# Two-layer bidirectional gated delta-rule trunk with convolution branch and gated feed-forward

A Trainium2 kernel in Tile, and a series of changes to it. Each change is traced through the code, then its result is given.

The kernel runs two layers over 1040 columns, which are 16 leading columns and eight chunks of 128. `dense` multiplies weights and activations that are split into high and low float32r parts, accumulates three matmuls per k in a PSUM bank ("acc" unless `pool` is passed), evacuates the bank, and then pops one entry from each of `jobs`, `jobs2` and `jobs3`. Through those lists the chunk products, the row-length sums and the inversion of the triangular blocks in `Pd` are traced between the projections. A two-direction scan then reads the inverted blocks together with rows staged in DRAM, and an output projection and a feed-forward part follow. Waits follow from the order in which accesses to a tile are traced, slots are handed out per tag, and `after` adds ordering edges.

## The inputs

The reference program's inputs, by name, type and shape:

~~~text
x: float32 [1, 1024, 1024]
meta_tokens: float32 [16, 1024]
norm1_w: float32 [2, 1024]
w_in: float32 [2, 1024, 3600]
conv_qkv_w: float32 [2, 3, 1536]
a_log: float32 [2, 2, 4]
dt_bias: float32 [2, 2, 4]
dn_norm_w: float32 [2, 128]
sc_conv_w: float32 [2, 3, 512]
w_out: float32 [2, 1024, 1024]
norm2_w: float32 [2, 1024]
w_gate_up: float32 [2, 1024, 5632]
w_down: float32 [2, 2816, 1024]
final_norm_w: float32 [1024]
~~~

## The kernel

This version passes the check below. Parts that the changes do not touch are left out, as marked.

~~~python
from contextlib import ExitStack
import concourse.bass as bass
import concourse.tile as tile
from concourse import mybir
from concourse._compat import with_exitstack
F32 = mybir.dt.float32
F32R = mybir.dt.float32r
BF16 = mybir.dt.bfloat16
AF = mybir.ActivationFunctionType
ALU = mybir.AluOpType
DEPTH = 2
D = 1024
KT = 8
NMETA = 16
L = 1040
H = 4
HD = 128
FT = 22
EPS = 1e-6
WK = 4
BIG = 1e30
C_ID, C_UT, C_LT, C_NF, C_NB, C_SEL, C_SEL2, C_MISC = 0, 128, 256, 384, 512, 640, 656, 672
C_W = 673
P_L = 65
P_N1, P_N2, P_CV, P_SC, P_DN = 0, 8, 16, 52, 64
P_W = 2 * P_L + 8
FULL = [(0, 348), (348, 694), (694, 1040)]
TAIL = [(16, 528), (528, 1040)]
FIN = [(16, 528), (528, 784), (784, 1040)]
NF = 4
NP = (FT - NF) // 2
@with_exitstack
def trunk(ctx: ExitStack, tc: tile.TileContext, xT, w_in, w_ba, w_out, w_gu, w_dn,
          par_d, alog_d, dtb_d, cst_d, eye_d, out):
    nc = tc.nc
    sb = ctx.enter_context(tc.tile_pool(name="sb", bufs=1))
    wp = ctx.enter_context(tc.tile_pool(name="wp", bufs=3))
    dram = ctx.enter_context(tc.tile_pool(name="dram", bufs=1, space=bass.MemoryType.DRAM))
    psp = ctx.enter_context(tc.tile_pool(name="psp", bufs=2, space=bass.MemoryType.PSUM))
# ... lines 40 to 43 left out
    def big(tag, dt=F32):
        return sb.tile([128, 4, L], dt, tag=tag, name=nm(tag))
    def row(tag, dt=F32, bufs=1):
        return sb.tile([128, L], dt, tag=tag, bufs=bufs, name=nm(tag))
    def t2k(tag):
        return sb.tile([128, 4, 128], F32, tag="ck2", bufs=5, name=nm(tag))
    def c4k(tag="c"):
        return sb.tile([128, L], F32, tag="c", bufs=2, name=nm(tag))
    def bank(tag):
        return psp.tile([128, 512], F32, tag=tag, bufs={"acc": 3, "a": 1, "f": 2, "b": 2}[tag], name=nm("p" + tag))
    def pa():
        return bank("a")
    turn = [0]
    def pacc():
        return bank("acc")
# ... lines 59 to 62 left out
    def after(ins, prev):
        if prev is not None:
            tc.add_manual_dep(ins.ins, prev.ins.name, dep, reason="order")
        return ins
    def at_prio(p):
        tc.cur_priority = p
# ... lines 69 to 77 left out
    par = sb.tile([128, P_W], F32, name="par")
    dma(par, par_d)
    ones = sb.tile([128, 128], F32, name="ones")
    nc.vector.memset(ones, 1.0)
    epsc = sb.tile([128, 1], F32, name="epsc")
# ... lines 83 to 98 left out
    def wsplit(src, hi, lo, raw=None):
        kk = src.shape[1]
        if raw is None:
            raw = wp.tile([128, WK, 128], F32, tag="raw", bufs=2, name=nm("raw"))
# ... lines 103 to 105 left out
    def wload(src, nk):
        res = []
        step = min(nk, WK)
        for k0 in range(0, nk, step):
            kk = min(step, nk - k0)
            hi = wp.tile([128, WK, 128], F32R, tag="whi", name=nm("whi"))
            lo = wp.tile([128, WK, 128], F32R, tag="wlo", name=nm("wlo"))
            wsplit(src[:, k0:k0 + kk, :], hi[:, 0:kk, :], lo[:, 0:kk, :])
            for k in range(kk):
                res.append((hi[:, k, :], lo[:, k, :]))
        return res
    last_mm = [None]
    ends_ = []
    def dense(ws, xs, chunks, evac, pool=None, order=None):
        for (n0, n1) in chunks:
            n = n1 - n0
            ps = (pool or pacc)()
            K = len(xs)
            here = tc.cur_priority
            if mmp[0] is not None:
                at_prio(mmp[0])
            ks = order if order and n1 == L else range(K)
            for i, k in enumerate(ks):
                (wh, wl), (xh, xl) = ws[k], xs[k]
                mm(ps[:, :n], wh, xh[:, n0:n1], start=(i == 0), stop=False)
                mm(ps[:, :n], wh, xl[:, n0:n1], start=False, stop=False)
                last_mm[0] = mm(ps[:, :n], wl, xh[:, n0:n1], start=False, stop=(i == K - 1))
            ends_.append(last_mm[0])
            if mmp[0] is not None:
                mmp[0] = tc.cur_priority
                at_prio(here)
            here = tc.cur_priority
            if evp[0] is not None:
                at_prio(evp[0])
            evac(ps[:, :n], n0, n1)
            if evp[0] is not None:
                evp[0] = tc.cur_priority
                at_prio(here)
            for q in (jobs, jobs2, jobs3):
                f = q.pop(0) if q else None
                if f is not None:
                    f()
    def split_scaled(h, wcol, xh, xl):
        act(out=xh, in_=h, func=AF.Copy, scale=wcol)
        return stt(out=xl, in0=h, scalar=wcol, in1=xh.bitcast(F32), op0=ALU.mult, op1=ALU.subtract)
    def add_sq(h, ss, first, add=nc.vector.tensor_tensor, dve=False, prev=None):
        if first:
            after(act(out=ss, in_=h, func=AF.Square), prev)
# ... lines 154 to 161 left out
    def finish_rstd(ss, chunks):
        for j, (n0, n1) in enumerate(chunks):
# ... lines 164 to 167 left out
            nc.vector.reciprocal(out=ss[:, n0:n1], in_=ss[:, n0:n1])
    def finish_bc(ss, n0, n1, dst, ps=None, r=None):
        e = (n1 - n0) // 4
        sums = ps is None
# ... lines 172 to 182 left out
    S = [(("a0", "a1", "a2"), "a3"), (("b0", "b1", "b2"), "b3")]
    def new_x(tags):
        (t0, t1, t2), r = tags
        A, B, C = big(t0, F32R), big(t1, F32R), big(t2, F32R)
        R = [row(r, F32R, 3) for _ in range(3)] + [row(r + "f", F32R)]
# ... lines 188 to 197 left out
    def fetch(m0, m1, n0, n1):
        dma(h0[m0 // 4][:, m0 % 4:m0 % 4 + m1 - m0, n0:n1], xT[m0:m1, :, n0:n1].rearrange("k p n -> p k n"))
    def parts(k, n0, n1):
        split_scaled(hv[k][:, n0:n1], par[:, P_N1 + k:P_N1 + k + 1], x[k][0][:, n0:n1], x[k][1][:, n0:n1])
# ... lines 202 to 224 left out
    def first_sums():
# ... lines 226 to 233 left out
        finish_bc(ss, 0, L, dram.tile([4, 260], F32, name=nm("rsd")), fps)
    ident = sb.tile([128, 128], F32, name="ident")
    utri = sb.tile([128, 128], F32, name="utri")
    ltri = sb.tile([128, 128], F32, name="ltri")
    sel = sb.tile([128, 36], F32, name="sel")
    sel2 = sb.tile([128, 16], F32, name="sel2")
    misc = sb.tile([128, 1], F32, name="misc")
# ... lines 241 to 251 left out
    alog = sb.tile([128, 2, 8], F32, name="alog")
    dtb = sb.tile([128, 2, 8], F32, name="dtb")
# ... lines 254 to 256 left out
    for l in range(DEPTH):
        last = l == DEPTH - 1
        X, Y = S[l % 2], S[1 - l % 2]
# ... lines 260 to 262 left out
        base = tc.cur_priority
        o0 = 16 if last else 0
        ochunks = TAIL if last else FULL
        def inproj(i, evac, pool=None, chunks=FULL, order=None):
            ws = pre.pop(i) if i in pre else wload(w_in[l, i], KT)
            dense(ws, x, chunks, evac, pool, order)
        def to_row(t):
            def f(ps, n0, n1):
                tt(out=t[:, n0:n1], in0=ps, in1=rstd[:, n0:n1], op=ALU.mult)
            return f
        def to_row_late(t):
            def f(ps, n0, n1):
                nc.vector.tensor_copy(t[:, n0:n1], ps)
            return f
        def trow():
            return row(Y[1], F32, 3)
        def conv(src, dst, wc, prev=None):
            after(act(out=dst, in_=src, func=AF.Copy, scale=pcol(wc + 1)), prev)
            stt(out=dst[:, 1:L], in0=src[:, 0:L - 1], scalar=pcol(wc), in1=dst[:, 1:L], op0=ALU.mult, op1=ALU.add)
            stt(out=dst[:, 0:L - 1], in0=src[:, 1:L], scalar=pcol(wc + 2), in1=dst[:, 0:L - 1], op0=ALU.mult, op1=ALU.add)
        szd = dram.tile([4, 128, L], F32, name=nm("szd"))
        yd = dram.tile([4, 128, L], F32, name=nm("yd"))
        vkd = dram.tile([9, 128, 2, 512], F32, name=nm("vkd"))
        aqd = dram.tile([9, 2, 128, 512], F32, name=nm("aqd"))
        gd = dram.tile([72, 128], F32, name=nm("gd"))
        rnd = dram.tile([8, L], F32, name=nm("rnd"))
        od = dram.tile([9, 128, 512], F32, name=nm("od"))
        hd = dram.tile([KT, 128, L], F32, name=nm("hd"))
        m0d = dram.tile([2, 2, 4, 16, 16], F32, name=nm("m0d"))
        rsd = [dram.tile([4, 260], F32, name=nm("rsd")) for _ in range(2)]
        off = sb.tile([128, 2, 128], F32, tag="off", name=nm("off"))
# ... lines 294 to 310 left out
        def gates():
            tt(out=bat, in0=bat, in1=rstd, op=ALU.mult)
            ps = bank("b")
            for c in range(9):
                s0 = 0 if c == 0 else 16 + 128 * (c - 1)
                mm(ps[:, c * 16:(c + 1) * 16], bat[:, s0:s0 + 128], sel2, start=True, stop=True)
            def small(n):
                return sb.tile([128, 2, 9, 4], F32, tag=n, name=nm(n))
            def fl(t):
                return t.rearrange("p a b c -> p (a b c)")
            g, negG, nGb, negE, gl, bkd = (small(n) for n in ("g", "negG", "nGb", "negE", "gl", "bkd"))
            scr = gt[:, 1, :]
            sv = [scr[:, 144 * i:144 * i + 144] for i in range(4)]
            psv = ps[:, 0:144].rearrange("p (c q e) -> p c q e", c=9, q=2)
            for d in range(2):
                tt(out=sv[0][:, 36 * d:36 * d + 36].rearrange("p (c h) -> p c h", c=9), in0=psv[:, :, 1, 4 * d:4 * d + 4],
                   in1=dtb[:, l, 4 * d:4 * d + 4].unsqueeze(1).to_broadcast([128, 9, 4]), op=ALU.add)
                ts(out=sv[0][:, 72 + 36 * d:108 + 36 * d].rearrange("p (c h) -> p c h", c=9), in0=psv[:, :, 0, 4 * d:4 * d + 4], scalar1=-1.0, scalar2=None, op0=ALU.mult)
            act(out=sv[1], in_=sv[0], func=AF.Abs)
            act(out=sv[1], in_=sv[1], func=AF.Exp, scale=-1.0)
            ts(out=sv[2], in0=sv[1], scalar1=2.0, scalar2=None, op0=ALU.add)
            nc.vector.reciprocal(out=sv[2], in_=sv[2])
            tt(out=sv[1], in0=sv[1], in1=sv[2], op=ALU.mult)
            tt(out=sv[2], in0=sv[1], in1=sv[1], op=ALU.mult)
            ts(out=sv[3], in0=sv[2], scalar1=1.0 / 17.0, scalar2=None, op0=ALU.mult)
            for q in (15, 13, 11, 9, 7, 5, 3):
                stt(out=sv[3], in0=sv[3], scalar=1.0 / q, in1=sv[2], op0=ALU.add, op1=ALU.mult)
            stt(out=sv[3], in0=sv[3], scalar=1.0, in1=sv[1], op0=ALU.add, op1=ALU.mult)
            ts(out=sv[0], in0=sv[0], scalar1=0.0, scalar2=None, op0=ALU.max)
            stt(out=sv[0], in0=sv[3], scalar=2.0, in1=sv[0], op0=ALU.mult, op1=ALU.add)
            nA = scr[:, 600:608]
            act(out=nA, in_=alog[:, l, :], func=AF.Exp)
            ts(out=nA, in0=nA, scalar1=-1.0, scalar2=None, op0=ALU.mult)
            for d in range(2):
                tt(out=g[:, d], in0=sv[0][:, 36 * d:36 * d + 36].rearrange("p (c h) -> p c h", c=9),
                   in1=nA[:, 4 * d:4 * d + 4].unsqueeze(1).to_broadcast([128, 9, 4]), op=ALU.mult)
                ts(out=g[:, d, 0, :], in0=g[:, d, 0, :], scalar1=mask16, scalar2=None, op0=ALU.mult)
            psG = bank("b")
            for d in range(2):
                mm(psG[:, 36 * d:36 * d + 36], (utri, ltri)[d], fl(g)[:, 36 * d:36 * d + 36], start=True, stop=True)
            mm(psG[:, 72:144], ones, fl(g), start=True, stop=True)
            ts(out=fl(negG), in0=psG[:, 0:72], scalar1=-1.0, scalar2=None, op0=ALU.mult)
            psT = bank("b")
            nc.tensor.transpose(psT[0:72, 0:128], fl(negG), ident)
            grows = gt[0:72, 2, 0:128]
            nc.vector.tensor_copy(grows, psT[0:72, 0:128])
            dma(gd, grows)
            tt(out=fl(nGb), in0=fl(negG), in1=sv[0][:, 72:144], op=ALU.subtract)
            act(out=fl(negE), in_=psG[:, 0:72], func=AF.Exp)
            ts(out=fl(negE), in0=fl(negE), scalar1=-1.0, scalar2=None, op0=ALU.mult)
            tt(out=fl(bkd), in0=psG[:, 72:144], in1=fl(nGb), op=ALU.add)
            act(out=fl(bkd), in_=fl(bkd), func=AF.Exp)
            act(out=fl(gl), in_=psG[:, 72:144], func=AF.Exp)
            m0_col(0, bkd[:, 0, 0, :])
            if not last:
                m0_col(1, negE[:, 1, 0, :])
            return g, negG, nGb, negE, gl, bkd
        kq = {"q": big(Y[0][1]), "k": big(Y[0][0])}
        QT, KTt = kq["q"], kq["k"]
        def normalise(dst, l2, r):
            r4 = row(Y[1] + "f")[:, 0:260]
            act(out=r4, in_=l2[:, 0:260], func=AF.Sqrt, scale=1.0, bias=epsc)
            nc.vector.reciprocal(out=r4, in_=r4)
            for h in range(H):
                qdma(rnd[r + h].rearrange("(a c) -> a c", a=4), r4.rearrange("(a b) c -> a b c", b=32)[:, h, :])
            for h in range(H):
                bc = c4k("bc")
                qdma(bc, rnd[r + h].partition_broadcast(128))
                tt(out=dst[:, h, :], in0=dst[:, h, :], in1=bc, op=ALU.mult)
        def k_out(c, prev):
            n = 16 if c == 0 else 128
            s0 = 0 if c == 0 else 16 + 128 * (c - 1)
            ps = pa()
            for h in range(H):
                after(nc.tensor.transpose(ps[:, h * 128:(h + 1) * 128], KTt[:, h, s0:s0 + 128], ident), prev if h == 0 else None)
            n = max(n, 32)
            kt = t2k("kt")
            act(out=kt[0:n].rearrange("p a b -> p (a b)"), in_=ps[0:n], func=AF.Copy)
            adma(vkd[c, 0:n, 1, :], kt[0:n].rearrange("p a b -> p (a b)"))
        at0 = [sb.tile([128, 32], F32, tag=f"at0{d}", name=nm("at0")) for d in range(2)]
        Z0 = [sb.tile([128, 32], F32, tag=f"Z0{d}", name=nm("Z0")) for d in range(2)]
        m0 = sb.tile([128, 3], F32, tag="m0", name=nm("m0"))
        ex = sb.tile([128, 128], F32, tag="ex", name=nm("ex"))
# ... lines 394 to 397 left out
        def pack(to, src):
            for h in range(H):
                dma(to[32 * h:32 * h + 16, :], src[h])
        def m0_col(i, src):
            for h in range(H):
                act(out=m0[32 * h:32 * h + 16, i:i + 1], in_=src[0:16, h:h + 1], func=AF.Copy)
        dirs0 = [0] if last else [0, 1]
        dtd = dram.tile([9, 2, 128, 512], F32, name=nm("dtd"))
        Pd, Pv = [], []
        def span(c):
            return (16, 0) if c == 0 else (128, 16 + 128 * (c - 1))
        ptm = []
        metas = []
        def chunk_g(c):
            if not Pd:
                Pd.extend(sb.tile([128, 4 * L], F32, tag=f"P{d}", name=nm("P")) for d in range(2))
                Pv.extend(p[:, 0:4096].rearrange("p (q i) -> p q i", i=128) for p in Pd)
                p_ = sb.tile([128, 4 * L], F32, tag=Y[0][2], name=nm("ptm"))
                ptm.extend(p_[:, 512 * i:512 * i + 512].rearrange("p (h i) -> p h i", h=4) for i in range(8))
            n, s0 = span(c)
            for d in (dirs0 if c == 0 else (0, 1)):
                gr = ptm[(2 * c + d) % 8]
                adma(gr[0:n, :, 0:n], gd[36 * d + 4 * c:36 * d + 4 * c + 4, 0:n].partition_broadcast(n))
                for h in range(H):
                    stt(out=gr[0:n, h, 0:n], in0=gr[0:n, h, 0:n], scalar=nGb[0:n, d, c, h:h + 1], in1=off[0:n, d, 0:n], op0=ALU.subtract, op1=ALU.add)
                act(out=gr[0:n, :, 0:n], in_=gr[0:n, :, 0:n], func=AF.Exp, scale=-1.0)
                if c > 0 or not last:
                    adma(dtd[c, d].rearrange("p (h i) -> p h i", h=4)[0:n, :, 0:n], gr[0:n, :, 0:n])
        def chunk_p(c):
            n, s0 = span(c)
            kk = bank("b").rearrange("p (h i) -> p h i", h=4)
            for h in range(H):
                end = mm(kk[:, h, 0:n], KTt[:, h, s0:s0 + 128], KTt[:, h, s0:s0 + n], start=True, stop=True)
                if h == 0:
                    after(end, last_mm[0])
            k_out(c, end)
            for d in (dirs0 if c == 0 else (0, 1)):
                gr = ptm[(2 * c + d) % 8]
                P0 = t2k("p0")[0:16, :, 0:16] if c == 0 else None
                dst = P0 if c == 0 else Pv[d][:, 4 * c - 4:4 * c, :]
                tt(out=dst, in0=kk[0:n, :, 0:n], in1=gr[0:n, :, 0:n], op=ALU.mult)
                if c == 0:
                    dma(m0d[d, 0].rearrange("h j i -> j h i"), P0)
                    def meta(d=d):
                        mt = t2k("mt").rearrange("p a b -> p (a b)")[0:4].rearrange("p (w a b) -> p w a b", w=2, a=16)
                        Wm, Zm = mt[:, 0], mt[:, 1]
                        Tm = t2k("mt").rearrange("p a b -> p (a b)")[0:4, 0:256].rearrange("p (a b) -> p a b", a=16)
                        dma(Wm, m0d[d, 0])
                        dma(Zm, eye_d[0:4, :, :][:, 0:16, 0:16])
                        for s in (range(15, 0, -1) if d == 0 else range(0, 15)):
                            r0, r1, a0, a1 = (0, s, s, 16) if d == 0 else (s + 1, 16, 0, s + 1)
                            sh = [4, r1 - r0, a1 - a0]
                            ptt(out=Tm[:, r0:r1, a0:a1], in0=Wm[:, r0:r1, s:s + 1].to_broadcast(sh), in1=Zm[:, s:s + 1, a0:a1].to_broadcast(sh), op=ALU.mult)
                            ptt(out=Zm[:, r0:r1, a0:a1], in0=Zm[:, r0:r1, a0:a1], in1=Tm[:, r0:r1, a0:a1], op=ALU.subtract)
                        dma(m0d[d, 1], Zm)
                        pack(Z0[d][:, 0:16], m0d[d, 1])
                    metas.append(meta)
            if c in (0, 5) and metas:
                metas.pop(0)()
# ... lines 457 to 464 left out
        def chunk_a(c):
            if c == 0:
                return None if last else chunk_a0()
            n, s0 = span(c)
            qk = bank("b").rearrange("p (h i) -> p h i", h=4)
            low(lambda: [mm(qk[0:n, h, 0:n], KTt[:, h, s0:s0 + n], QT[:, h, s0:s0 + n], start=True, stop=True) for h in range(H)])
            for d in (0, 1):
                dt_ = t2k("dt")
                adma(dt_[0:n, :, 0:n], dtd[c, d].rearrange("p (h i) -> p h i", h=4)[0:n, :, 0:n])
                tt(out=dt_, in0=qk[0:n, :, 0:n], in1=dt_[0:n, :, 0:n], op=ALU.mult)
                dma(aqd[c, d], dt_.rearrange("p a b -> p (a b)"))
        B = [slice(32 * b, 32 * b + 32) for b in range(4)]
        inv = {}
        def sub_start():
            tile_ = big(Y[0][2]).rearrange("p a b -> p (a b)")
            inv["W"], inv["X"] = tile_[:, 0:2048], tile_[:, 2048:4096]
            W, Xi = (inv[n].rearrange("p (d a b) -> p d a b", d=2, a=32) for n in "WX")
            dg = [c4k("x")[:, 0:1024].rearrange("p (a b) -> p a b", a=32) for _ in range(2)]
            for d in range(2):
                dma(Xi[:, d], eye_d)
                for b in range(4):
                    act(out=dg[d][B[b]], in_=Pv[d][B[b], :, B[b]], func=AF.Copy)
                nc.vector.transpose(out=W[:, d] if d == 0 else W[:, d].rearrange("p r c -> p c r"), in_=dg[d].rearrange("p q i -> p i q"))
        def substitute():
            W, Xi = (inv[n].rearrange("p (d a b) -> p d a b", d=2, a=32) for n in "WX")
            Tm = c4k("Tm")
            for j in range(0, 31):
                sh = [128, 2, 31 - j, j + 1]
                t = Tm[:, 0:2 * sh[2] * sh[3]].rearrange("p (d a b) -> p d a b", d=2, a=sh[2])
                tt(out=t, in0=W[:, :, j + 1:32, j:j + 1].to_broadcast(sh), in1=Xi[:, :, j:j + 1, 0:j + 1].to_broadcast(sh), op=ALU.mult)
                tt(out=Xi[:, :, j + 1:32, 0:j + 1], in0=Xi[:, :, j + 1:32, 0:j + 1], in1=t, op=ALU.subtract)
        def invert():
            Xi = inv["X"].rearrange("p (d a b) -> p d a b", d=2, a=32)
            XB = [c4k("e")[:, 0:1024].rearrange("p (q c) -> p q c", q=32) for _ in range(2)]
            ZB = inv["W"].rearrange("p (d q i) -> p d q i", d=2, q=32)
            for d in range(2):
                rows, cols = (Xi[:, d], Xi[:, d].rearrange("p i c -> p c i"))[::1 - 2 * d]
                nc.vector.transpose(out=XB[d].rearrange("p q c -> p c q"), in_=cols)
                nc.vector.transpose(out=ZB[:, d].rearrange("p q i -> p i q"), in_=rows)
                for b in range(4):
                    act(out=Pv[d][B[b], :, B[b]], in_=ZB[B[b], d], func=AF.Copy)
            pairs = [(0, 0, 1), (0, 2, 3), (1, 3, 2), (1, 1, 0)]
            XF = inv["W"].rearrange("p (q c) -> p q c", q=32)
            QS = inv["X"][:, 0:1024].rearrange("p (q c) -> p q c", q=32)
            XS = inv["X"].rearrange("p (q c) -> p q c", q=32)
            for d, f, s in (pairs[0], pairs[2]):
                fo, so = 32 * (f % 2), 32 * (s % 2)
                nc.vector.tensor_copy(XF[B[f], :, fo:fo + 32], XB[d][B[f]])
                nc.vector.tensor_copy(XF[B[s], :, so:so + 32], XB[d][B[s]])
                nc.vector.memset(XF[B[f], :, so:so + 32], 0.0)
            halves = [slice(0, 16), slice(16, 32)]
            H64 = [slice(0, 64), slice(64, 128)]
            kw = dict(start=True, stop=True, skip_group_check=True)
            def view(t, c):
                return t.rearrange("p (q c) -> p q c", c=c)
            banks_ = {}
            def first(part):
                if part == 0:
                    banks_["1"] = [view(bank("f"), 32) for _ in halves]
                pss = banks_["1"]
                def turn(q):
                    out = []
                    for i in range(2):
                        out += [mm(pss[i][B[s ^ 2 * i], q, :], Pv[d][B[f], 16 * i + q, B[s]], XB[d][B[f], 16 * i + q, :], **kw) for (d, f, s) in pairs]
                    return out
                low(lambda: [turn(q) for q in range(8 * part, 8 * part + 8)][0][0], True)
                if part == 1:
                    act(out=QS[:, halves[0], :], in_=pss[0], func=AF.Copy, scale=-1.0)
                    act(out=QS[H64[0], halves[1], :], in_=pss[1][H64[1]], func=AF.Copy, scale=-1.0)
                    act(out=QS[H64[1], halves[1], :], in_=pss[1][H64[0]], func=AF.Copy, scale=-1.0)
            def second_third(qs, part):
                if part == 0:
                    banks_["2"] = [view(bank(t), 32) for t in "bf"]
                ps2, ps3 = banks_["2"]
                def turn(q):
                    out = [mm(ps2[B[f], q - qs.start, :], QS[B[s], q, :], Pv[d][B[s], q, B[s]], **kw) for (d, f, s) in pairs]
                    return out + [mm(ps3[B[s], q - qs.start, :], Pv[d][B[s], q, B[s]], QS[B[s], q, :], **kw) for (d, f, s) in (pairs[0], pairs[2])]
                low(lambda: [turn(q) for q in range(qs.start + 8 * part, qs.start + 8 * part + 8)][0][0], True)
                if part == 0:
                    return
                for d, f, s in (pairs[0], pairs[2]):
                    fo = 32 * (f % 2)
                    nc.vector.tensor_copy(XF[B[s], qs, fo:fo + 32], ps3[B[s]])
                for i, (d, f, s) in enumerate(pairs):
                    if i % 2:
                        act(out=Pv[d][B[f], qs, B[s]], in_=ps2[B[f]], func=AF.Copy)
                    else:
                        nc.vector.tensor_copy(Pv[d][B[f], qs, B[s]], ps2[B[f]])
            eights = [slice(8 * i, 8 * i + 8) for i in range(4)]
            def fourth():
                pss = [view(bank("fb"[i % 2]), 64) for i in range(4)]
                def turns(i):
                    out = []
                    for q in range(8):
                        for j in (i, i + 1):
                            for d in range(2):
                                F_, S_ = H64[d], H64[1 - d]
# ... lines 562 to 570 left out
            def fifth():
                pss = [view(bank("fb"[i % 2]), 64) for i in range(4)]
                def turns(i):
                    out = []
                    for q in range(8):
                        for j in (i, i + 1):
                            for d in range(2):
                                F_, S_ = H64[d], H64[1 - d]
# ... lines 579 to 581 left out
                for j in range(4):
                    for d in range(2):
                        F_, S_ = H64[d], H64[1 - d]
                        to, ps = Pv[d][F_, eights[j], S_], pss[j][F_ if j % 2 == 0 else S_]
                        if d == 0:
                            act(out=to, in_=ps, func=AF.Copy)
                        else:
                            nc.vector.tensor_copy(to, ps)
            return ([lambda i=i: first(i) for i in range(2)] + [None] + [lambda qs=qs, i=i: second_third(qs, i) for qs in halves for i in range(2)]
                    + [None, fourth, None, fifth])
        l2s = {}
        def sums(which, q, sq_):
            if which not in l2s:
                l2s[which] = bank("f")
            for j, (n0, n1) in enumerate([(260 * j, 260 * j + 260) for j in range(4)]):
                one = mm(l2s[which][32 * j:32 * j + 32, :n1 - n0], sel[:, 3 - q:35 - q], sq_[:, n0:n1], start=(q == 0), stop=(q == 3), skip_group_check=True)
                if j == 0:
                    after(one, last_mm[0])
            if q == 3 and which == "k":
                normalise(KTt, l2s["k"], 4)
            elif q == 3:
                query_lengths(l2s["q"])
        def query_lengths(l2):
# ... lines 605 to 610 left out
            for h in range(H):
                qdma(rows[9 * h:9 * h + 1, 0:16], rnd[h:h + 1, 0:16])
                qdma(rows[9 * h + 1:9 * h + 9, :], rnd[h, 16:L].rearrange("(c p) -> c p", p=128))
            def turn():
                ps = pa()
                low(lambda: nc.tensor.transpose(ps[:, 0:128], rows, ident))
                ts(out=g[:, 0].rearrange("p c h -> p h c"), in0=ps[:, 0:36].rearrange("p (h c) -> p h c", h=4), scalar1=HD * EPS, scalar2=HD * EPS * EPS, op0=ALU.mult, op1=ALU.add)
                if not last:
                    m0_col(2, g[:, 0, 0, :])
            jobs.append(turn)
        def lengths(which, q, row_, buf):
            act(out=row_, in_=row_, func=AF.Silu)
            act(out=buf, in_=row_, func=AF.Square)
            jobs.append(lambda: sums(which, q, buf))
# ... lines 625 to 638 left out
        for pos, i in enumerate(seq):
# ... lines 640 to 649 left out
            if late:
                tt(out=t, in0=t, in1=rstd, op=ALU.mult)
            dst = (QT if i < 4 else KTt)[:, hh, :]
            if l == 0 and pos == 0:
                pre[seq[2]] = wload(w_in[l, seq[2]], KT)
            conv(t, dst, P_CV + 3 * i, whi_done[0] if l == 0 and pos == 0 else None)
            if i >= 4:
                lengths("k", hh, dst, t)
            if pos == 2:
                g, negG, nGb, negE, gl, bkd = gates()
            nxt = seq[pos + 1] if pos < 7 else 8
            if nxt not in pre and pos + 1 >= len(opened):
                pre[nxt] = wload(w_in[l, nxt], KT)
            if pos == 3:
                jobs2.extend([None, lambda: chunk_g(0)])
                jobs2.extend([lambda c=c: (chunk_p(c), chunk_g(c + 1)) for c in range(8)] + [lambda: chunk_p(8)])
        for hh in range(4):
            lengths("q", hh, QT[:, hh, :], c4k("sq"))
        qs_ = jobs[-4:]
        del jobs[-4:]
        jobs.extend([None, None, None, lambda: [f() for f in qs_]])
        sub_start()
        substitute()
        mmp[0] = base + 1000000
        def z_tile(m):
            t = trow()
            inproj(12 + m, to_row(t), chunks=ochunks)
            t = t[:, o0:L]
            act(out=t, in_=t, func=AF.Silu)
            ts(out=t, in0=t, scalar1=pcol(P_DN), scalar2=None, op0=ALU.mult)
            dma(szd[m][:, o0:L], t)
        def low(f, hold=False):
            here = tc.cur_priority
            at_prio(mmp[0])
            one = f()
            if hold:
                after(one, last_mm[0])
            mmp[0] = tc.cur_priority
            at_prio(here)
# ... lines 689 to 706 left out
        for i in range(4):
# ... lines 708 to 711 left out
            act(out=v, in_=v, func=AF.Silu)
            jobs.extend([lambda i=i, v=v, c0=c0: v_store(i, v, c0) for c0 in (0, 1, 5)])
        def sc_tile(i):
            t0 = trow()
            inproj(16 + 3 * i, to_row(t0))
            tt(out=t0, in0=t0, in1=rstd, op=ALU.mult)
            def times(t):
                def f(ps, n0, n1):
                    tt(out=t[:, n0:n1], in0=ps, in1=t[:, n0:n1], op=ALU.mult)
                return f
            inproj(17 + 3 * i, times(t0))
            t2 = trow()
            conv(t0, t2, P_SC + 3 * i)
            if i < 3:
                t1 = trow()
                inproj(18 + 3 * i, to_row(t1), chunks=ochunks)
                tt(out=t2[:, o0:L], in0=t2[:, o0:L], in1=t1[:, o0:L], op=ALU.mult)
                dma(yd[i][:, o0:L], t2[:, o0:L])
            else:
                tt(out=t2, in0=t2, in1=rstd, op=ALU.mult)
                inproj(18 + 3 * i, times(t2), chunks=ochunks, order=(4, 5, 6, 7, 0, 1, 2, 3))
            return t2
        y3 = None
        for j, q in enumerate((4, 5, 0, 6, 7, 1, 2, 3)):
            lov[0] = j < 2
            if j == 1:
                jobs2.extend([lambda c=c: chunk_a(c) for c in ca])
            if j == 1:
                jobs3.extend([None] * 10 + invert())
            if q < 4:
                y3 = sc_tile(q)
            else:
                z_tile(q - 4)
        mmp[0] = None
        evp[0] = None
        assert not (jobs or jobs2 or jobs3)
        top = tc.cur_priority
        rec = sb.tile([128, 4 * L], F32, tag=Y[0][2], name=nm("rec"))
        O = QT
# ... lines 751 to 756 left out
        done = set()
        read = {}
        def v4(t, p=128):
            return t[0:p].rearrange("p (h e) -> p h e", h=4)
        ready, ends = [{}, {}], [None, None]
        def scan_step(d, c, first, final, tied=False, behind=None):
            n, s0 = 128, 16 + 128 * (c - 1)
            base = d * 2048
            V, K, A, sz = (rec[:, base + 512 * i:base + 512 * i + 512].rearrange("p (h e) -> p h e", h=4) for i in range(4))
            dma(V[0:n].rearrange("p h e -> p (h e)"), vkd[c, 0:n, 0, :])
            if not final:
                dma(K[0:n].rearrange("p h e -> p (h e)"), vkd[c, 0:n, 1, :])
            dma(A.rearrange("p h e -> p (h e)"), aqd[c, d])
            Zs = [Pv[d][:, (c - 1) * 4 + h, :] for h in range(4)]
            As = [A[:, h, :] for h in range(4)]
            b0, b1 = (v4(t) for t in bk[d])
            opened = [None]
            def group(ph):
                opened[0] = ph
            def gm(*args, **kw):
                one = mm(*args, **kw)
                if opened[0] is not None and tied:
                    after(one, ready[1 - d].get(opened[0]) if tied == 1 else ends[1 - d])
                if opened[0] == "A":
                    after(one, behind)
                opened[0] = None
                ends[d] = one
                return one
# ... lines 785 to 788 left out
            else:
                ks = b0
                group("A")
                for h in range(H):
                    gm(ks[0:n, h, :], KTt[:, h, s0:s0 + n], St[d][:, h, :], start=True, stop=True)
                r = vn
                for h in range(H):
                    ready[d]["B"] = stt(out=r[0:n, h, :], in0=ks[0:n, h, :], scalar=negE[0:n, d, c, h:h + 1], in1=V[0:n, h, :], op0=ALU.mult, op1=ALU.add)
            qs = None
            if not first:
                qs = qso[d]
                for h in range(H):
                    gm(b1[0:n, h, :], QT[:, h, s0:s0 + n], St[d][:, h, :], start=True, stop=True)
                for h in range(H):
                    act(out=qs[0:n, h, :], in_=b1[0:n, h, :], func=AF.Copy, scale=negE[0:n, d, c, h:h + 1])
            yield
            vr = b1
            group("B")
            for h in range(H):
                gm(vr[0:n, h, :], Zs[h], r[0:n, h, :], start=True, stop=True)
            for h in range(H):
                if not final:
                    ready[d]["C"] = act(out=vs[0:n, h, :], in_=vr[0:n, h, :], func=AF.Copy, scale=bkd[0:n, d, c, h:h + 1])
            ready[d]["C"] = read[d, c] = act(out=vn[0:n], in_=vr[0:n], func=AF.Copy)
            yield
            group("C")
            if not final:
                su = b0
                for h in range(H):
                    gm(su[:, h, :], K[0:n, h, :], vs[0:n, h, :], start=True, stop=True)
            po = b1
            for h in range(H):
                gm(po[0:n, h, :], As[h], vn[0:n, h, :], start=True, stop=True, skip_group_check=True)
            if not final:
                for h in range(H):
                    if first:
                        ready[d]["A"] = nc.vector.tensor_copy(St[d][:, h, :], su[:, h, :])
                    else:
                        ready[d]["A"] = stt(out=St[d][:, h, :], in0=St[d][:, h, :], scalar=gl[:, d, c, h:h + 1], in1=su[:, h, :], op0=ALU.mult, op1=ALU.add)
            pof = po.rearrange("p h e -> p (h e)")
            if c not in done:
                done.add(c)
# ... lines 831 to 835 left out
            else:
                finalize(c, n, s0, pof, qs, sz)
        def meta_step(d, tied=False, behind=None):
            base = d * 2048
            V, K = (rec[:, base + 512 * i:base + 512 * i + 128] for i in range(2))
            dma(V, vkd[0, 0:32, 0, :].rearrange("t (h e) -> h t e", h=4))
            b0, b1 = bk[d]
            vv = vvs[d]
            vn, qs = vv[:, 0:128], qso[d].rearrange("p h e -> p (h e)")[:, 0:128]
            P = [slice(32 * h, 32 * h + 32) for h in range(H)]
            J = [slice(32 * h, 32 * h + 16) for h in range(H)]
            def heads(ps, lhs, rhs, ph=None, start=True, stop=True):
                for h in range(H):
                    one = mm(ps[P[h], 0:128], lhs(h), rhs(h), start=start, stop=stop, skip_group_check=True)
                    if h == 0 and ph and tied:
                        after(one, ready[1 - d].get(ph) if tied == 1 else ends[1 - d])
                    if h == 0 and ph == "A":
                        after(one, behind)
                ends[d] = one
# ... lines 855 to 887 left out
            st = sb.tile([128, 4], F32, tag="st", bufs=2, name=nm("st"))[:, 0:1]
# ... lines 889 to 895 left out
        def finalize(c, n, s0, pof, qs, sz):
# ... lines 897 to 904 left out
            st = sb.tile([128, 4], F32, tag="st", bufs=2, name=nm("st"))
# ... lines 906 to 934 left out
        chunks = ochunks
        hb = [big(X[0][0]), big(X[0][1])]
        hr = [hb[m // 4][:, m % 4, :] for m in range(KT)]
        t0 = o0
        yh = big(X[0][2], F32R)
        ys, yt = [], []
        for i in range(4):
            t = trow() if i < 2 else (hb[1][:, i, :] if last else big("P1")[:, 0, :]) if i < 3 else y3
            if i < 3:
                dma(t[:, t0:L], yd[i][:, t0:L])
            yt.append(t)
            ys.append((yh[:, i, :], row(X[1], F32R, 3) if i < 3 else row(X[1] + "f", F32R)))
        for j, (n0, n1) in enumerate(chunks):
            for t, (hi, lo) in zip(yt, ys):
                after(act(out=hi[:, n0:n1], in_=t[:, n0:n1], func=AF.Copy), read.get((1, 2)) if j and not last else None)
                tt(out=lo[:, n0:n1], in0=t[:, n0:n1], in1=hi[:, n0:n1].bitcast(F32), op=ALU.subtract)
        def add_h(m, then=None):
            def f(ps, n0, n1):
                tt(out=hr[m][:, n0:n1], in0=ps, in1=hr[m][:, n0:n1], op=ALU.add)
                if then is not None:
                    then(n0, n1)
            return f
        def next_norm(m, xm, wcol, ss):
            def f(n0, n1):
                split_scaled(hr[m][:, n0:n1], wcol, xm[0][:, n0:n1], xm[1][:, n0:n1])
                add_sq(hr[m][:, n0:n1], ss[:, n0:n1], m == 0)
# ... lines 961 to 965 left out
        oh, ol = (sb.tile([128, 4, L], F32R, tag=f"P{d}", name=nm("o")) for d in range(2))
        E = (L - o0) // 4
        NB = 2 * E
# ... lines 969 to 1008 left out
        ad = dram.tile([FT, 128, L], F32, name=nm("ad"))
        ring = [None]
        wn = [0]
        def wslot(early=False):
            i = 0 if early else wn[0] % 7
            wn[0] += not early
            if i in (0, 2, 4):
                return tuple(wp.tile([128, WK, 128], F32R, tag=t, name=nm(t)) for t in ("whi", "wlo"))
# ... lines 1017 to 1019 left out
            return ring[0][:, j], ring[0][:, j + 1]
        def w_op(src, early=False):
            hi, lo = wslot(early)
            n = src.shape[1]
# ... lines 1024 to 1031 left out
        CW = E if E * 4 > 1024 else NB
        NJ = NB // CW
        def prod(ps, w, t, j, first, stop=True, prev=None):
            nk = w[0].shape[1]
            for k in range(nk):
# ... lines 1037 to 1044 left out
        def raw4(tag):
            if tag == "raw":
                return wp.tile([128, WK, 128], F32, tag="raw", bufs=2, name=nm("raw"))
            return t2k("rw")
        def part(t, z, j):
            v = half(t[:, o0:L], z)
            return v[:, j, :] if NJ == 2 else v
# ... lines 1052 to 1054 left out
        def pin(ps):
            return loc(ps, 0)
        NE = 5
        early, bks0 = {}, {}
        turn_e = [None]
        EARLY = [(0, 0), (1, 0), (0, 1), (1, 1), (2, 0), (3, 0), (2, 1), (3, 1), (4, 0), (4, 1)]
        ew = {}
        def early_weights(i):
            f, q = EARLY[i]
            A = raw4("raw")
# ... lines 1065 to 1074 left out
        npar = sb.tile([128, 4], F32, tag="npar", name=nm("npar"))
        ts(out=npar, in0=par[:, l * P_L + P_N2:l * P_L + P_N2 + 4], scalar1=-1.0, scalar2=None, op0=ALU.mult)
        X0, X1 = hb
        T = {}
# ... lines 1079 to 1128 left out
        SEVEN = ("P5", "P2", "P3", "P1", "P6", "P7", "P4") if last else ("P5", "P3", "P2", "P1", "P6", "P7", "P4")
        BH = {"P2": (1, 0), "P3": (1, 1), "P1": (0, 0), "P7": (0, 0), "P4": (1, 0)}
        NBK = NP // 3
        UNITS = [(p, b, m) for p in SEVEN for b in range(NBK) for m in range(4)]
        td = dram.tile([NP, 128, NB], F32, name=nm("td"))
# ... lines 1134 to 1158 left out
        def s_sum(which, n):
            S = s_raw(n)
# ... lines 1161 to 1164 left out
        def s_under(f):
            adds = []
            for i, n in enumerate({18: range(0, 4), 19: range(4, 8), 20: (8, 9), 21: (10, 11)}.get(f, ())):
                S = s_raw(n)
# ... lines 1169 to 1182 left out
        def w_unit(u):
# ... lines 1184 to 1186 left out
            if i in (0, 4, 6):
                hi, lo = (wp.tile([128, WK, 128], F32R, tag=t, name=nm(t)).rearrange("p a b -> p (a b)")[:, 0:384] for t in ("whi", "wlo"))
# ... lines 1189 to 1242 left out
        LEAD = 5
# ... lines 1244 to 1270 left out
        TB, us, rows, gate = {}, [], [], []
        def halves(t, n):
            return t[:, 0:n], t[:, n:2 * n]
        def quarter(k, j):
# ... lines 1275 to 1312 left out
        for f in range(FT):
# ... lines 1314 to 1320 left out
            W = {}
# ... lines 1322 to 1375 left out
            def block():
                P = [pbank(), ps["c", 1] if NJ == 2 else pbank(), ps["c", 0]]
                A, (B, C, D) = kw, bw
                def bp(b, w, k, t, first=False):
                    wh, wl = (v[:, k:k + 2, :] for v in w)
                    for i in range(2):
# ... lines 1382 to 1484 left out
        TO = {"P2": (0, 0, ALU.add), "P1": (0, 0, ALU.add), "P5": (1, 1, ALU.add), "P3": (0, 1, ALU.add),
              "P6": (0, 1, ALU.add), "P7": (1, 1, ALU.add), "P4": (1, 0, ALU.add)}
        FIRST = {"P2": (0, 0), "P5": (1, 1), "P3": (0, 1), "P7": (1, 0)}
# ... lines 1488 to 1532 left out
        else:
# ... lines 1534 to 1551 left out
            for (n0, n1) in FIN:
                e = (n1 - n0) // 4
                sv = ss[:, n0:n1]
                ps = bank("a")
                def summed(v, first, end):
                    for j in range(4):
                        mm(ps[32 * j:32 * j + 32, 0:e], ones[:, 0:32], v[:, e * j:e * j + e], start=first, stop=end, skip_group_check=True)
# ... lines 1559 to 1580 left out
_NAMES = ["xT", "w_in", "w_ba", "w_out", "w_gu", "w_dn", "par", "alog", "dtb", "cst", "eye"]
# ... lines 1582 to 1627 left out
def kernel(**inputs):
# ... lines 1629 to 1634 left out
    for name in _NAMES:
        arrays[f"in_{name}"] = lay[name]
        args.append(nc.dram_tensor(f"in_{name}", lay[name].shape, mybir.dt.from_np(lay[name].dtype), kind="ExternalInput").ap())
    args.append(nc.dram_tensor("out_0", (8, 128, 1024), F32, kind="ExternalOutput").ap())
# ... lines 1639 to 1644 left out
~~~

## The check

Each version is built for the chip and then run in the instruction-level simulator with its race detector on. The run must end, and the outputs must be finite and agree with the reference within bounds. A version can fail by a data race (a PSUM bank conflict among them), a semaphore race, a deadlock, NaN or inf, wrong values, a read of memory that it has not written, or a refusal by the build. The simulator fills memory that was never written with NaN and refuses most reads of bytes that still belong to an earlier tile. Tile gives a tile its slot at its first write; tiles of one tag take their slots in the order in which the code first writes them, while other ready work may be reordered; a deadlock over slots is found when the kernel is built.

## Change 1, to the kernel above

~~~diff
--- before.py
+++ after.py
@@ -517,31 +517,23 @@
             kw = dict(start=True, stop=True, skip_group_check=True)
             def view(t, c):
                 return t.rearrange("p (q c) -> p q c", c=c)
-            banks_ = {}
-            def first(part):
-                if part == 0:
-                    banks_["1"] = [view(bank("f"), 32) for _ in halves]
-                pss = banks_["1"]
+            def first():
+                pss = [view(bank("f"), 32) for _ in halves]
                 def turn(q):
                     out = []
                     for i in range(2):
                         out += [mm(pss[i][B[s ^ 2 * i], q, :], Pv[d][B[f], 16 * i + q, B[s]], XB[d][B[f], 16 * i + q, :], **kw) for (d, f, s) in pairs]
                     return out
-                low(lambda: [turn(q) for q in range(8 * part, 8 * part + 8)][0][0], True)
-                if part == 1:
-                    act(out=QS[:, halves[0], :], in_=pss[0], func=AF.Copy, scale=-1.0)
-                    act(out=QS[H64[0], halves[1], :], in_=pss[1][H64[1]], func=AF.Copy, scale=-1.0)
-                    act(out=QS[H64[1], halves[1], :], in_=pss[1][H64[0]], func=AF.Copy, scale=-1.0)
-            def second_third(qs, part):
-                if part == 0:
-                    banks_["2"] = [view(bank(t), 32) for t in "bf"]
-                ps2, ps3 = banks_["2"]
+                low(lambda: [turn(q) for q in range(16)][0][0], True)
+                act(out=QS[:, halves[0], :], in_=pss[0], func=AF.Copy, scale=-1.0)
+                act(out=QS[H64[0], halves[1], :], in_=pss[1][H64[1]], func=AF.Copy, scale=-1.0)
+                act(out=QS[H64[1], halves[1], :], in_=pss[1][H64[0]], func=AF.Copy, scale=-1.0)
+            def second_third(qs):
+                ps2, ps3 = (view(bank(t), 32) for t in "bf")
                 def turn(q):
                     out = [mm(ps2[B[f], q - qs.start, :], QS[B[s], q, :], Pv[d][B[s], q, B[s]], **kw) for (d, f, s) in pairs]
                     return out + [mm(ps3[B[s], q - qs.start, :], Pv[d][B[s], q, B[s]], QS[B[s], q, :], **kw) for (d, f, s) in (pairs[0], pairs[2])]
-                low(lambda: [turn(q) for q in range(qs.start + 8 * part, qs.start + 8 * part + 8)][0][0], True)
-                if part == 0:
-                    return
+                low(lambda: [turn(q) for q in range(qs.start, qs.stop)][0][0], True)
                 for d, f, s in (pairs[0], pairs[2]):
                     fo = 32 * (f % 2)
                     nc.vector.tensor_copy(XF[B[s], qs, fo:fo + 32], ps3[B[s]])
@@ -587,8 +579,7 @@
                             act(out=to, in_=ps, func=AF.Copy)
                         else:
                             nc.vector.tensor_copy(to, ps)
-            return ([lambda i=i: first(i) for i in range(2)] + [None] + [lambda qs=qs, i=i: second_third(qs, i) for qs in halves for i in range(2)]
-                    + [None, fourth, None, fifth])
+            return [first, None, lambda: second_third(halves[0]), lambda: second_third(halves[1]), None, fourth, None, fifth]
         l2s = {}
         def sums(which, q, sq_):
             if which not in l2s:
@@ -737,7 +728,7 @@
             if j == 1:
                 jobs2.extend([lambda c=c: chunk_a(c) for c in ca])
             if j == 1:
-                jobs3.extend([None] * 10 + invert())
+                jobs3.extend([None] * 7 + invert())
             if q < 4:
                 y3 = sc_tile(q)
             else:
@@ -939,7 +930,7 @@
         yh = big(X[0][2], F32R)
         ys, yt = [], []
         for i in range(4):
-            t = trow() if i < 2 else (hb[1][:, i, :] if last else big("P1")[:, 0, :]) if i < 3 else y3
+            t = trow() if i < 2 else hb[1][:, i, :] if i < 3 else y3
             if i < 3:
                 dma(t[:, t0:L], yd[i][:, t0:L])
             yt.append(t)
~~~

The change merges the two-part jobs of `first` and `second_third`, shortens the `None` run ahead of `invert()` to seven, and stages the third `yd` row in `hb[1]` in both layers. Two things are to be checked: whether banks "f" and "b" are free when the merged jobs take them, and whether `hb[1][:, 2, :]` is split into `yh` before the residual is loaded there.

`first` writes its two "f" banks in 16 turns and reads both with three `act` copies in the same job. `second_third` writes and reads one "b" and one "f" bank per job. Both tags have two buffers. `chunk_a` also reads its "b" bank, with two `tt`, in the job that fills it. The query `sums` job stands behind three `None`, while `z_tile(0)` and the seven `None` alone give at least nine pops. No bank's release therefore waits on a job traced after its next taker. Seven `None` and eight entries make 15, against 38 remaining chunks in the last layer (three z tiles of 2, four sc tiles of 8).

`hb[1][:, 2, :]` is first written by `dma(t[:, t0:L], yd[i][:, t0:L])`. The split loop follows directly and reads it with `act` into `hi` and `tt` into `lo`. The printed code is unbroken from the creation of `hb` to the end of that loop and holds no residual load. A load into `hr[6]` is therefore traced after those reads and waits for them, in both layers. The last layer of the kernel above already stages the row there.

Verdict: it passes the check.

Result: the version passed the check.

## Change 2, to the kernel above

~~~diff
--- before.py
+++ after.py
@@ -115,7 +115,7 @@
                 res.append((hi[:, k, :], lo[:, k, :]))
         return res
     last_mm = [None]
-    ends_ = []
+    ends_, evacs = [], []
     def dense(ws, xs, chunks, evac, pool=None, order=None):
         for (n0, n1) in chunks:
             n = n1 - n0
@@ -137,7 +137,7 @@
             here = tc.cur_priority
             if evp[0] is not None:
                 at_prio(evp[0])
-            evac(ps[:, :n], n0, n1)
+            evacs.append(evac(ps[:, :n], n0, n1))
             if evp[0] is not None:
                 evp[0] = tc.cur_priority
                 at_prio(here)
@@ -268,7 +268,7 @@
             dense(ws, x, chunks, evac, pool, order)
         def to_row(t):
             def f(ps, n0, n1):
-                tt(out=t[:, n0:n1], in0=ps, in1=rstd[:, n0:n1], op=ALU.mult)
+                return tt(out=t[:, n0:n1], in0=ps, in1=rstd[:, n0:n1], op=ALU.mult)
             return f
         def to_row_late(t):
             def f(ps, n0, n1):
@@ -483,7 +483,11 @@
             for d in range(2):
                 dma(Xi[:, d], eye_d)
                 for b in range(4):
-                    act(out=dg[d][B[b]], in_=Pv[d][B[b], :, B[b]], func=AF.Copy)
+                    if d == 0:
+                        act(out=dg[d][B[b]], in_=Pv[d][B[b], :, B[b]], func=AF.Copy)
+                    else:
+                        nc.vector.tensor_copy(dg[d][B[b]], Pv[d][B[b], :, B[b]])
+            for d in (1, 0):
                 nc.vector.transpose(out=W[:, d] if d == 0 else W[:, d].rearrange("p r c -> p c r"), in_=dg[d].rearrange("p q i -> p i q"))
         def substitute():
             W, Xi = (inv[n].rearrange("p (d a b) -> p d a b", d=2, a=32) for n in "WX")
@@ -497,9 +501,9 @@
             Xi = inv["X"].rearrange("p (d a b) -> p d a b", d=2, a=32)
             XB = [c4k("e")[:, 0:1024].rearrange("p (q c) -> p q c", q=32) for _ in range(2)]
             ZB = inv["W"].rearrange("p (d q i) -> p d q i", d=2, q=32)
-            for d in range(2):
+            def turn_back(d):
                 rows, cols = (Xi[:, d], Xi[:, d].rearrange("p i c -> p c i"))[::1 - 2 * d]
-                nc.vector.transpose(out=XB[d].rearrange("p q c -> p c q"), in_=cols)
+                after(nc.vector.transpose(out=XB[d].rearrange("p q c -> p c q"), in_=cols), evacs[-1])
                 nc.vector.transpose(out=ZB[:, d].rearrange("p q i -> p i q"), in_=rows)
                 for b in range(4):
                     act(out=Pv[d][B[b], :, B[b]], in_=ZB[B[b], d], func=AF.Copy)
@@ -507,11 +511,12 @@
             XF = inv["W"].rearrange("p (q c) -> p q c", q=32)
             QS = inv["X"][:, 0:1024].rearrange("p (q c) -> p q c", q=32)
             XS = inv["X"].rearrange("p (q c) -> p q c", q=32)
-            for d, f, s in (pairs[0], pairs[2]):
-                fo, so = 32 * (f % 2), 32 * (s % 2)
-                nc.vector.tensor_copy(XF[B[f], :, fo:fo + 32], XB[d][B[f]])
-                nc.vector.tensor_copy(XF[B[s], :, so:so + 32], XB[d][B[s]])
-                nc.vector.memset(XF[B[f], :, so:so + 32], 0.0)
+            def fill():
+                for d, f, s in (pairs[0], pairs[2]):
+                    fo, so = 32 * (f % 2), 32 * (s % 2)
+                    nc.vector.tensor_copy(XF[B[f], :, fo:fo + 32], XB[d][B[f]])
+                    nc.vector.tensor_copy(XF[B[s], :, so:so + 32], XB[d][B[s]])
+                    nc.vector.memset(XF[B[f], :, so:so + 32], 0.0)
             halves = [slice(0, 16), slice(16, 32)]
             H64 = [slice(0, 64), slice(64, 128)]
             kw = dict(start=True, stop=True, skip_group_check=True)
@@ -587,7 +592,7 @@
                             act(out=to, in_=ps, func=AF.Copy)
                         else:
                             nc.vector.tensor_copy(to, ps)
-            return ([lambda i=i: first(i) for i in range(2)] + [None] + [lambda qs=qs, i=i: second_third(qs, i) for qs in halves for i in range(2)]
+            return ([lambda: turn_back(0), lambda: (turn_back(1), fill()), None] + [lambda i=i: first(i) for i in range(2)] + [None] + [lambda qs=qs, i=i: second_third(qs, i) for qs in halves for i in range(2)]
                     + [None, fourth, None, fifth])
         l2s = {}
         def sums(which, q, sq_):
@@ -653,21 +658,16 @@
             if l == 0 and pos == 0:
                 pre[seq[2]] = wload(w_in[l, seq[2]], KT)
             conv(t, dst, P_CV + 3 * i, whi_done[0] if l == 0 and pos == 0 else None)
-            if i >= 4:
-                lengths("k", hh, dst, t)
+            lengths("kq"[i < 4], hh, dst, t)
             if pos == 2:
                 g, negG, nGb, negE, gl, bkd = gates()
             nxt = seq[pos + 1] if pos < 7 else 8
             if nxt not in pre and pos + 1 >= len(opened):
                 pre[nxt] = wload(w_in[l, nxt], KT)
             if pos == 3:
-                jobs2.extend([None, lambda: chunk_g(0)])
-                jobs2.extend([lambda c=c: (chunk_p(c), chunk_g(c + 1)) for c in range(8)] + [lambda: chunk_p(8)])
-        for hh in range(4):
-            lengths("q", hh, QT[:, hh, :], c4k("sq"))
-        qs_ = jobs[-4:]
-        del jobs[-4:]
-        jobs.extend([None, None, None, lambda: [f() for f in qs_]])
+                jobs2.extend([None, lambda: chunk_g(0), None, None])
+                jobs2.append(lambda: (chunk_p(0), chunk_g(1), chunk_p(1), chunk_g(2)))
+                jobs2.extend([lambda c=c: (chunk_p(c), chunk_g(c + 1)) for c in range(2, 8)] + [lambda: chunk_p(8)])
         sub_start()
         substitute()
         mmp[0] = base + 1000000
@@ -717,7 +717,7 @@
             tt(out=t0, in0=t0, in1=rstd, op=ALU.mult)
             def times(t):
                 def f(ps, n0, n1):
-                    tt(out=t[:, n0:n1], in0=ps, in1=t[:, n0:n1], op=ALU.mult)
+                    return tt(out=t[:, n0:n1], in0=ps, in1=t[:, n0:n1], op=ALU.mult)
                 return f
             inproj(17 + 3 * i, times(t0))
             t2 = trow()
@@ -737,7 +737,7 @@
             if j == 1:
                 jobs2.extend([lambda c=c: chunk_a(c) for c in ca])
             if j == 1:
-                jobs3.extend([None] * 10 + invert())
+                jobs3.extend([None] * 7 + invert())
             if q < 4:
                 y3 = sc_tile(q)
             else:
~~~

The change queues the query lengths per head, turns `invert`'s transposes and fills into jobs ordered behind evacuations, splits `sub_start`'s copies over two engines, and respaces `jobs2` and `jobs3`. Two things are to be checked: whether `chunk_p(8)` is traced before `sub_start` reads `Pv`, and whether `ZB` is fully read before `fill` writes `XF`, as both lie in `inv["W"]`.

`jobs2` is extended at the end of position 3 with 4 + 1 + 6 + 1 = 12 entries. Positions 4 to 7 each project one full row, `FULL` has three chunks, and `dense` pops one entry per chunk, which is 12 pops. `chunk_p(8)` leaves on the twelfth. All 32 groups of `Pv[d]`, four from each of eight chunks, are thus written in the trace before the copies of `sub_start` read them.

In `jobs3`, `turn_back(0)` is one entry and `(turn_back(1), fill())` the next, and Python evaluates that tuple from left to right. Each `turn_back(d)` reads `ZB[:, d]` with four `act` copies, so all eight reads are traced before `fill` writes `XF` over the same 2048 columns, and the write waits.

`dense` appends to `evacs` before it pops, and both `to_row` and `times` now return their `tt`. The edge of `after` therefore points at an earlier instruction. The `XB` tiles of tag "c" are first written after `dg` and `Tm`, whose readers are all traced by then, so the two slots can be granted. The query rows are queued as the key rows are: each squares into its own `t`, and its `sums` job leaves in the next projection.

Verdict: it passes the check.

Result: the version passed the check.

## Change 3, to the kernel above

~~~diff
--- before.py
+++ after.py
@@ -737,7 +737,7 @@
             if j == 1:
                 jobs2.extend([lambda c=c: chunk_a(c) for c in ca])
             if j == 1:
-                jobs3.extend([None] * 10 + invert())
+                jobs3.extend([None] * 7 + invert())
             if q < 4:
                 y3 = sc_tile(q)
             else:
@@ -760,15 +760,20 @@
             return t[0:p].rearrange("p (h e) -> p h e", h=4)
         ready, ends = [{}, {}], [None, None]
         def scan_step(d, c, first, final, tied=False, behind=None):
-            n, s0 = 128, 16 + 128 * (c - 1)
+            n = 16 if c == 0 else 128
+            s0 = 0 if c == 0 else 16 + 128 * (c - 1)
             base = d * 2048
             V, K, A, sz = (rec[:, base + 512 * i:base + 512 * i + 512].rearrange("p (h e) -> p h e", h=4) for i in range(4))
             dma(V[0:n].rearrange("p h e -> p (h e)"), vkd[c, 0:n, 0, :])
             if not final:
                 dma(K[0:n].rearrange("p h e -> p (h e)"), vkd[c, 0:n, 1, :])
-            dma(A.rearrange("p h e -> p (h e)"), aqd[c, d])
-            Zs = [Pv[d][:, (c - 1) * 4 + h, :] for h in range(4)]
-            As = [A[:, h, :] for h in range(4)]
+            if c > 0:
+                dma(A.rearrange("p h e -> p (h e)"), aqd[c, d])
+                Zs = [Pv[d][:, (c - 1) * 4 + h, :] for h in range(4)]
+                As = [A[:, h, :] for h in range(4)]
+            else:
+                Zs = [Z0[d][:, h, :] for h in range(4)]
+                As = [at0[d][:, h, :] for h in range(4)]
             b0, b1 = (v4(t) for t in bk[d])
             opened = [None]
             def group(ph):
~~~

The change starts the jobs of `invert()` three places earlier in `jobs3` and gives `scan_step` a chunk-0 size, offset and operands. Two things are to be checked: whether the banks "f" and "b" that `invert()` now takes earlier can be granted beside those of `chunk_a`, and whether every call of `scan_step` has `c` above 0, so that its operands are those of before.

`invert()` returns eleven entries, so with seven `None` ahead `jobs3` holds 18. The projections from j = 1 on have 38 chunks in the last layer and 45 in the first, so the list empties before the `assert`. `first(0)` takes both "f" slots on the eighth pop. The query `sums` job sits only three `None` deep in `jobs`, so the earlier "f" banks have their readers traced by then. `second_third` holds one "b" bank over two pops, which leaves the other slot. Should a `chunk_a` fall between them, it fills its "b" bank and reads it with two `tt` in the same job, so its release does not wait on the inversion.

`scan_step` had n = 128 and `s0` = 16 + 128 * (c - 1). A call with c at 0 would slice from -112 and load 128 rows of `vkd[0]`, of which `k_out` stores 32. The kernel above passes, so no such call exists, and `meta_step` loads chunk 0 itself. For c from 1 on, the new expressions give the same n, `s0`, `Zs` and `As`. The three-index forms of the two-dimensional `Z0[d]` and `at0[d]` are never evaluated.

Verdict: it passes the check.

Result: the version passed the check.

## Change 4, on top of change 2

~~~diff
--- before.py
+++ after.py
@@ -665,7 +665,7 @@
             if nxt not in pre and pos + 1 >= len(opened):
                 pre[nxt] = wload(w_in[l, nxt], KT)
             if pos == 3:
-                jobs2.extend([None, lambda: chunk_g(0), None, None])
+                jobs2.extend([None, None, lambda: chunk_g(0), None])
                 jobs2.append(lambda: (chunk_p(0), chunk_g(1), chunk_p(1), chunk_g(2)))
                 jobs2.extend([lambda c=c: (chunk_p(c), chunk_g(c + 1)) for c in range(2, 8)] + [lambda: chunk_p(8)])
         sub_start()
~~~

The change moves `chunk_g(0)` one place later in `jobs2`, leaving the number of entries and the position of the following jobs as they were. Two things are to be checked: whether `chunk_g(0)` still creates `Pd`, `Pv` and `ptm` and fills its `ptm` slices before `chunk_p(0)` reads them, and whether the later first writes of those tiles still get their slots.

`chunk_g(0)` now leaves `jobs2` on the third pop, and the combined entry that begins with `chunk_p(0)` still leaves on the fifth. The first call of `chunk_g` finds `Pd` empty and creates `Pd`, `Pv` and `ptm`. It then fills `ptm[0]`, and `ptm[1]` too where `dirs0` has two directions. `chunk_p(0)` reads just those slices, so it follows their load, `stt` and `act`. The inputs `nGb` and `gd` come from `gates()`, which ran at position 2, before the list was extended at position 3.

The `ptm` tile has tag `Y[0][2]`. The next tile of that tag is the one in `sub_start`, and it is first written by `dma(Xi[:, d], eye_d)`. The list still has 4 + 1 + 6 + 1 = 12 entries, and the four remaining positions of three chunks each give 12 pops. `chunk_p(8)`, the last reader of `ptm`, is therefore traced before that write, which simply waits for the slot. `Pd` is first written by `chunk_p`, whose place in the list is the same. The order of first writes within each tag stays, and the move puts no access to a tile behind the next taker of its slot, so every slot can be granted.

Verdict: it passes the check.

Result: the version passed the check.

## Change 5, on top of change 2

~~~diff
--- before.py
+++ after.py
@@ -666,8 +666,7 @@
                 pre[nxt] = wload(w_in[l, nxt], KT)
             if pos == 3:
                 jobs2.extend([None, lambda: chunk_g(0), None, None])
-                jobs2.append(lambda: (chunk_p(0), chunk_g(1), chunk_p(1), chunk_g(2)))
-                jobs2.extend([lambda c=c: (chunk_p(c), chunk_g(c + 1)) for c in range(2, 8)] + [lambda: chunk_p(8)])
+                jobs2.extend([lambda c=c: (chunk_p(c), chunk_g(c + 1)) for c in range(8)] + [lambda: chunk_p(8)])
         sub_start()
         substitute()
         mmp[0] = base + 1000000
~~~

The change replaces the combined `jobs2` entry for chunks 0 and 1 with one entry per chunk, so that the list grows by one. Two things are to be checked: whether `dense` pops every entry, `chunk_p(8)` included, before `sub_start` reads `Pv`, and whether each `chunk_p(c)` still finds its `ptm` slices filled by `chunk_g(c)` and not yet reused.

`jobs2` is extended at the end of position 3 with 4 entries, then eight pairs, then `chunk_p(8)`, which makes 13. Only positions 4 to 7 remain before `sub_start()`. Each projects one full row over the three chunks of `FULL`, and `dense` pops one entry per chunk, so 12 entries leave. The twelfth is `(chunk_p(7), chunk_g(8))`, and `chunk_p(8)` stays in the list.

`sub_start` then copies `Pv[d][B[b], :, B[b]]`, which covers all 32 groups. `chunk_p(c)` writes groups `4 * c - 4:4 * c`, so groups 28 to 31 belong to chunk 8 and nothing has written them. The write comes with a later projection. Traced after the read, it is made to wait for the read and cannot supply it.

The `ptm` slices are in order: `chunk_p(c)` reads slices 2c and 2c + 1 modulo 8, and `chunk_g(c + 1)` behind it fills the next two. The fault is the unwritten tail of `Pd`.

Verdict: it reads memory that it has not written, or goes out of bounds.

Result: the version read memory that it had not written, or went out of bounds.

~~~text
RuntimeError: Attempt to read data for sbuf tensor P_105_837 (id: 85) accessed memory that's partially uninitialized
~~~
